# A change to a kernel

A Trainium2 kernel in Tile. Each change is traced through the code before it is run; then its result is given, and at the end why.

## The inputs

From the reference program:

~~~python
D_MODEL = 1024
BATCH = 1
SEQ = 2048
DEPTH = 1
HEAD_DIM = 64
N_Q_HEADS = 8
N_KV_HEADS = 2
Q_PER_KV = N_Q_HEADS // N_KV_HEADS
ATTN_WIDTH = N_Q_HEADS * HEAD_DIM
KV_WIDTH = N_KV_HEADS * HEAD_DIM
WINDOW = 128
ATTN_BLOCK = 128
ROPE_THETA = 10000.0
SSM_HEADS = 8
SSM_HEAD_DIM = 64
SSM_WIDTH = SSM_HEADS * SSM_HEAD_DIM
SSM_GROUPS = 2
HEADS_PER_GROUP = SSM_HEADS // SSM_GROUPS
D_STATE = 128
CONV_WIDTH = 4
CHUNK = 128
CONV_CH = SSM_WIDTH + 2 * SSM_GROUPS * D_STATE
MIX_WIDTH = ATTN_WIDTH + SSM_WIDTH
IN_PROJ = ATTN_WIDTH + 2 * KV_WIDTH + SSM_WIDTH + CONV_CH + SSM_HEADS
D_FF = -(-8 * D_MODEL // (3 * 256)) * 256
N_MOD = 6
EPS = 1e-6
kernel_name = "hymba_swa_sink_ssd_adaln_layer"
~~~

The reference program's inputs, by name, type and shape:

~~~text
x: float32 [1, 2048, 1024]
c: float32 [1, 1024]
positions: int32 [1, 2048]
w_ada: float32 [1, 1024, 6144]
b_ada: float32 [1, 6144]
norm1_w: float32 [1, 1024]
w_in: float32 [1, 1024, 2312]
conv_w: float32 [1, 4, 1024]
conv_b: float32 [1, 1024]
dt_bias: float32 [1, 8]
a_log: float32 [1, 8]
d_skip: float32 [1, 8]
attn_sinks: float32 [1, 8]
ssm_norm_w: float32 [1, 512]
w_out: float32 [1, 1024, 1024]
norm2_w: float32 [1, 1024]
w_gate_up: float32 [1, 1024, 5632]
w_down: float32 [1, 2816, 1024]
final_norm_w: float32 [1024]
~~~

## The kernel

This version passes the check below. Parts that the changes do not touch are left out, as marked.

~~~python
import math
from contextlib import ExitStack
import numpy as np
import concourse.bass as bass
import concourse.tile as tile
from concourse import mybir
from concourse.masks import make_identity
from concourse._compat import with_exitstack
F32 = mybir.dt.float32
F32R = mybir.dt.float32r
I32 = mybir.dt.int32
AF = mybir.ActivationFunctionType
ALU = mybir.AluOpType
P = 128
S = 2048
D = 1024
KT = D // P
T = 512
NB = S // T
NT = T // P
FF = 2816
NF = FF // P
G = 4
# ... lines 24 to 30 stand in the diff
TWO_PI_1 = 6.25
TWO_PI_2 = float((np.float32(2 * math.pi - 6.25).view(np.int32) & np.int32(-4096)).view(np.float32))
# ... lines 33 to 36 left out
def hymba_layer(ctx, tc, xT, crow, pos, wada, vecs, rows, wq, wkv, wz, wx, wo, wgu, wd4, wd2, outT):
    nc = tc.nc
    cst = ctx.enter_context(tc.tile_pool(name="cst", bufs=1))
    wt = ctx.enter_context(tc.tile_pool(name="wt", bufs=1))
    fw = ctx.enter_context(tc.tile_pool(name="fw", bufs=1))
    mixing, projecting = ExitStack(), ExitStack()
    sb = mixing.enter_context(tc.tile_pool(name="mix", bufs=1, side="right"))
    xp = projecting.enter_context(tc.tile_pool(name="mxp", bufs=1))
    ip = projecting.enter_context(tc.tile_pool(name="inp", bufs=1))
    pp = ctx.enter_context(tc.tile_pool(name="pp", bufs=1, space=bass.MemoryType.PSUM))
    dr = ctx.enter_context(tc.tile_pool(name="dr", bufs=1, space=bass.MemoryType.DRAM))
    def big(tag, bufs, dt=F32, pool=sb):
        return pool.tile([P, T], dt, name=tag, tag=tag, bufs=bufs)
    def pair(tag, bufs, dt=F32R, pool=sb):
        two = pool.tile([P, 2, T], dt, name=tag, tag=tag, bufs=bufs)
        return two[:, 0, :], two[:, 1, :]
    def bank(tag, bufs):
        return pp.tile([P, T], F32, name=tag, tag=tag, bufs=bufs)
    def dense():
        return bank("d", 4)
    def side_bank(i):
# ... lines 58 to 63 stand in the diff
        def m1(self):
            return small([P, 2 * P], "m1", self.n1, pool=self.pool)
        def m2(self):
# ... lines 67 to 79 stand in the diff
    nc.sync.dma_start(row, rows.broadcast_to([P, 32]))
    posi = const([P, S // P], "posi", I32, pool=ip)
# ... lines 82 to 86 left out
    ident = const([P, P], "ident", pool=cst)
    make_identity(nc, ident)
    ones = const([P, P], "ones", pool=cst)
# ... lines 90 to 113 left out
    def silu_c(i):
        cs, th = csil[:, i * T:(i + 1) * T], big("s", 3, pool=fw)
        nc.scalar.activation(th, cs, AF.Tanh, scale=0.5)
        nc.vector.scalar_tensor_tensor(cs, th, 1.0, cs, ALU.add, ALU.mult)
    mod = const([P, 48], "mod", pool=cst)
    part = const([P, 48], "part", pool=ip)
    def ada(i, m):
        w = m().rearrange("p h t -> p (h t)").bitcast(F32)
        nc.sync.dma_start(w, wada[i])
        nc.vector.tensor_tensor_reduce(w, w, csil, 0.5, b_ada[:, i:i + 1], ALU.mult, ALU.add, mod[:, i:i + 1])
    def ada_later(i):
        halves = [slice(0, T), slice(T, D)]
# ... lines 126 to 132 stand in the diff
            nc.vector.tensor_tensor_reduce(w, w, csil[:, hs], 0.5, src, ALU.mult, ALU.add, dst)
        yield
    dsh = const([P, 4], "dsh", pool=cst)
    scl1 = const([P, 8], "scl1", pool=ip)
    scl2 = const([P, 8], "scl2", pool=cst)
    sh1, gate1, sh2, gate2 = (mod[:, i * 8:(i + 1) * 8] for i in (0, 2, 3, 5))
    cos = const([P, S // P, HALF], "cos", pool=ip)
    sin = const([P, S // P, HALF], "sin", pool=ip)
    def rope_tables():
        posf = const([P, S // P], "posf", pool=ip)
        nc.vector.tensor_copy(posf, posi)
        ang = big("s", 3, pool=fw)
# ... lines 145 to 151 stand in the diff
            nc.vector.tensor_scalar(k, k, ROUND, turn, ALU.subtract, ALU.subtract)
            nc.vector.scalar_tensor_tensor(r, k, -TWO_PI_1, ang, ALU.mult, ALU.add)
            nc.vector.scalar_tensor_tensor(r, k, -TWO_PI_2, r, ALU.mult, ALU.add)
# ... lines 155 to 160 stand in the diff
        nc.vector.tensor_scalar(a.bitcast(I32), ms.bitcast(I32), 1, None, ALU.logical_shift_right)
        nc.vector.tensor_scalar(y.bitcast(I32), a.bitcast(I32), -1.0, float(0x5F3759DF), ALU.mult, ALU.add)
        if eng is nc.gpsimd:
            eng.tensor_scalar(xh, ms, -0.5, 0.0, ALU.mult, ALU.add)
            for _ in range(3):
                eng.tensor_tensor(a, y, y, ALU.mult)
                eng.tensor_tensor(b, a, xh, ALU.mult)
                eng.tensor_scalar(a, b, 1.0, 1.5, ALU.mult, ALU.add)
                eng.tensor_tensor(y, a, y, ALU.mult)
            return
        for _ in range(3):
# ... lines 172 to 174 left out
    def split(x, into):
        hi, lo = into
        nc.scalar.activation(hi, x, AF.Copy)
        split.last = nc.vector.tensor_tensor(lo, x, hi.bitcast(F32), ALU.subtract)
        return hi, lo
    split_d = {}
    def weight(src, n, key, store):
        two = wt.tile([P, 2, 528], F32R, name="w", tag="w", bufs=SPLIT)
        hi, lo = two[:, 0, :n], two[:, 1, :n]
        if key in split_d:
            nc.sync.dma_start(two[:, :, :n].bitcast(F32), split_d[key])
            return hi, lo
        raw = wt.tile([P, 528], F32, name="raw", tag="raw", bufs=RAW)
        nc.sync.dma_start(raw[:, :n], src)
        nc.scalar.activation(hi, raw[:, :n], AF.Copy)
# ... lines 190 to 197 stand in the diff
        mm3.last = nc.tensor.matmul(out, alo, bhi, start=False, stop=last)
    def square_into(acc, x, first, eng=nc.gpsimd, tmp=tmp):
        if first:
            nc.scalar.activation(acc, x, AF.Square)
        else:
            sq = tmp()[:, 0:x.shape[1]]
            nc.scalar.activation(sq, x, AF.Square)
            eng.tensor_tensor(acc, acc, sq, ALU.add)
    def rstd(acc, eng=nc.vector, st=None):
# ... lines 207 to 212 stand in the diff
        y = small([P, NT], "rstd", 5, pool=cst)[:, 0:n]
        rsqrt(y, ms, n, eng)
        return y
    def spread(y, eng=nc.vector, bc=None):
        dg, n = tmp(), y.shape[1]
        for t in range(n):
            spread.last = eng.tensor_scalar(dg[:, t * P:(t + 1) * P], ident, y[:, t:t + 1], 0.0, ALU.mult, ALU.add)
        bc = (norm_bank() if bc is None else bc)[:, 0:n * P]
        nc.tensor.matmul(bc, ones, dg[:, 0:n * P], start=True, stop=True)
        return bc
    def modulated(x, bc, scale, shift, into):
        h = tmp()
# ... lines 225 to 231 stand in the diff
        load_x.last = nc.sync.dma_start(x, xT[b, d])
        return x
    def halved(two):
        return two[:, 0, :], two[:, 1, :]
# ... lines 236 to 251 stand in the diff
    xs_d = [dr.tile([8, P, T], F32, name=f"xs{b}") for b in range(NB)]
    dt_of = {}
    def staged():
        return small([P, 256], "so", 4, pool=ip)
    def rope(dst, src, heads, gt):
        s4 = src.rearrange("p (h two j) -> p h two j", two=2, j=HALF)
        d4 = dst.rearrange("p (h two j) -> p h two j", two=2, j=HALF)
        tm = big("s", 3, pool=fw)[:, :heads * 64]
        t4 = tm.rearrange("p (h two j) -> p h two j", two=2, j=HALF)
        c = cos[:, gt, :].unsqueeze(1).broadcast_to([P, heads, HALF])
        s = sin[:, gt, :].unsqueeze(1).broadcast_to([P, heads, HALF])
        for i in range(2):
            nc.vector.tensor_tensor(d4[:, :, i, :], s4[:, :, i, :], c, ALU.mult)
# ... lines 265 to 276 stand in the diff
                    ts = slice(t * P, (t + 1) * P)
                    mm3(out, h[k][0][:, ts], h[k][1][:, ts], whi[:, cs], wlo[:, cs],
                        k == 0 and i % per == 0, k == KT - 1 and i % per == per - 1)
            if kp < KT // 2 - 1 and (per == 2 or kp % 2):
                yield
# ... lines 282 to 291 stand in the diff
                        ts = slice(t * P, (t + 1) * P)
                        for c in range(2):
                            cs = slice(e * 256, e * 256 + 256)
                            mm3(qb[t][:, c * 256:c * 256 + 256], h[k][0][:, ts], h[k][1][:, ts],
                                ws[c][0][:, cs], ws[c][1][:, cs], k == 0 and c == 0, k == KT - 1 and c == 1)
                yield
# ... lines 298 to 320 stand in the diff
            ps = dense()
# ... lines 322 to 328 stand in the diff
                    mm3(ps, whi[:, ws], wlo[:, ws], h[k][0], h[k][1], k == 0, k == KT - 1)
            cin = small([P, T + 3], "cin", 2, pool=ip)
            nc.gpsimd.tensor_copy(cin[:, 0:3], halo[:, c, :])
            nc.scalar.copy(cin[:, 3:T + 3], ps)
            nc.gpsimd.tensor_copy(halo[:, c, :], cin[:, T:T + 3])
            cv, th, o = big("s", 3, pool=fw), big("s", 3, pool=fw), big("sx", 2, pool=ip)
            nc.scalar.activation(cv, cin[:, 0:T], AF.Identity, scale=conv_w[:, c, 0:1], bias=conv_b[:, c:c + 1])
            nc.scalar.activation(th, cin[:, 1:1 + T], AF.Copy, scale=conv_w[:, c, 1:2])
            nc.vector.scalar_tensor_tensor(cv, ps, conv_w[:, c, 3:4], cv, ALU.mult, ALU.add)
            nc.vector.scalar_tensor_tensor(th, cin[:, 2:2 + T], conv_w[:, c, 2:3], th, ALU.mult, ALU.add)
# ... lines 339 to 353 stand in the diff
    carry = {"state": None}
    neg_a = const([P, 8], "neg_a")
    k_ring = const([P, 2, 2, 2, P], "k_ring", F32R)
    v_ring = const([P, 4 * 192 + 64], "v_ring", F32R)
    nc.gpsimd.memset(k_ring.bitcast(F32), 0.0)
    nc.gpsimd.memset(v_ring.bitcast(F32), 0.0)
    def steps(b):
        x32 = dt_of[b].rearrange("p t h -> p (t h)")
        scr = tmp()
        u, r, s2, po, av = (scr[:, i * NT * 8:(i + 1) * NT * 8] for i in range(5))
        dt, a = small([P, NT, 8], "dtv", 1), av.rearrange("p (t h) -> p t h", h=8)
        dtf, af = dt.rearrange("p t h -> p (t h)"), a.rearrange("p t h -> p (t h)")
        nc.vector.scalar_tensor_tensor(u, x32, -1.0, x32, ALU.mult, ALU.max)
        nc.scalar.activation(u, u, AF.Exp, scale=-1.0)
        nc.vector.tensor_scalar(r, u, 2.0, None, ALU.add)
        nc.vector.reciprocal(r, r)
        nc.vector.tensor_tensor(u, u, r, ALU.mult)
        nc.vector.tensor_tensor(s2, u, u, ALU.mult)
        nc.vector.tensor_scalar(po, s2, 1.0 / 17, None, ALU.mult)
        for n in (15, 13, 11, 9, 7, 5, 3):
            nc.vector.scalar_tensor_tensor(po, po, 1.0 / n, s2, ALU.add, ALU.mult)
        nc.vector.scalar_tensor_tensor(po, po, 1.0, u, ALU.add, ALU.mult)
        nc.vector.tensor_scalar(u, x32, 0.0, None, ALU.max)
        nc.vector.scalar_tensor_tensor(dtf, po, 2.0, u, ALU.mult, ALU.add)
        nc.vector.tensor_tensor(a, dt, neg_a.unsqueeze(1).broadcast_to([P, NT, 8]), ALU.mult)
        ahi = small([P, NT, 8], "ahi", 1, F32R)
        alo = small([P, NT, 8], "alo", 1)
        nc.vector.tensor_copy(ahi, a)
        nc.vector.tensor_tensor(alo, a, ahi.bitcast(F32), ALU.subtract)
        yield
        ps = bank("st", 1)
        nc.tensor.matmul(ps[:, 0:32], upper, af, start=True, stop=True)
        nc.tensor.matmul(ps[:, 32:64], later, af, start=True, stop=True)
        nc.tensor.matmul(ps[:, 64:96], ones, af, start=True, stop=True)
        ex = small([P, 3, NT, 8], "ex", 1)
        nc.scalar.activation(ex.rearrange("p k t h -> p (k t h)"), ps[:, 0:96], AF.Exp)
        return dt, ahi, alo, ex
# ... lines 391 to 394 left out
    def attentions(b, m):
        late = []
        def values_of(sms, slots, t):
            got = {}
            def turn(j):
                if j % 2 == 0:
                    got["pT"] = [m.m4().rearrange("p h t -> p (h t)").rearrange("p (b j k) -> p b j k", b=4, j=2)
                                 for _ in range(2)]
                transposed(sms[j], got["pT"], len(slots), j % 2)
            def sums(half):
                if half == 0:
# ... lines 406 to 420 stand in the diff
            nc.tensor.transpose(ps[:, 0:P], kv[:, 0:P], ident)
            for r in range(2):
                rs = slice(r * 64, (r + 1) * 64)
                nc.scalar.copy(k_ring[rs, 0, slot, r, :], ps[rs, 0:P])
                nc.vector.tensor_tensor(k_ring[rs, 1, slot, r, :], ps[rs, 0:P],
                                        k_ring[rs, 0, slot, r, :].bitcast(F32), ALU.subtract)
            ps = bank("at", 1)
# ... lines 428 to 432 left out
            nc.vector.scalar_tensor_tensor(qlo, ps, 0.125, qhi.bitcast(F32), ALU.mult, ALU.subtract)
            st = small([P, 4, 8], "ast", 1)
            yield
            sms = []
            for j in range(4):
                if held:
                    held[0](j)
# ... lines 440 to 445 stand in the diff
                    if j == 1:
                        yield
            load_values(kv, slot)
            if held:
                yield
            held = values_of(sms, slots, t)
        for j in range(4):
            held[0](j)
# ... lines 454 to 469 left out
        for i, slot in enumerate(slots):
# ... lines 471 to 493 left out
    def transposed(sm, pT, ns, at):
        ps = bank("at", 1)
# ... lines 496 to 498 left out
        ps = ps[:, :2 * P * ns].rearrange("p (b k) -> p b k", k=P)
        hi, lo = (pT[i][:, 0:2 * ns, at, :] for i in range(2))
        nc.scalar.activation(hi, ps, AF.Copy)
        nc.vector.tensor_tensor(lo, ps, hi.bitcast(F32), ALU.subtract)
    def values(out, pT, slots, half):
        po = bank("am", 1)[:, 0:2 * P]
        for s, slot in enumerate(slots):
            for r in range(2):
                b = 2 * s + r
                vhi, vlo = (v_ring[:, at:at + P] for at in (slot * 192 + r * 64, (2 + slot) * 192 + r * 64))
                phi, plo = (pT[i][:, b].rearrange("p j q -> p (j q)") for i in range(2))
# ... lines 510 to 516 stand in the diff
            hs, u = slice(4 * g, 4 * g + 4), m.m4()
            uhi, ulo = u[:, 0, :], u[:, 1, :]
# ... lines 519 to 532 left out
        def turned(y, o, ts):
            ps = bank("st", 1)
            for c in range(4):
                nc.tensor.transpose(ps[:, c * P:(c + 1) * P], y[:, c * P:(c + 1) * P], ident)
# ... lines 537 to 548 stand in the diff
            ps = bank("st", 1)
            for c in range(4):
                nc.tensor.transpose(ps[:, c * P:(c + 1) * P], x[c], ident)
            xdt, xsd, xdte = m.m2(), m.m2(), m.m2()
# ... lines 553 to 575 left out
            if old is not None:
                y = m.m2()
                yo = bank("st", 1)
# ... lines 579 to 582 left out
                nc.gpsimd.tensor_tensor(y, y, xsd, ALU.add)
# ... lines 584 to 589 stand in the diff
                                 xdte[:, g * 256:(g + 1) * 256], start=True, stop=True)
            new = big("state", 2)
            if old is not None:
                nc.gpsimd.tensor_tensor(by_head(new), by_head(old), bc64(etot), ALU.mult)
                nc.vector.tensor_tensor(new, new, st, ALU.add)
            else:
                nc.vector.tensor_copy(new, st)
# ... lines 597 to 605 left out
            o = m.m2()
            for g in range(2):
                nc.scalar.activation(o[:, g * 256:(g + 1) * 256], y[:, g * 256:(g + 1) * 256], AF.Square,
                                     accum_out=ss[:, g:g + 1])
            nc.vector.tensor_scalar(ss, ss, 1.0 / 256, EPS, ALU.mult, ALU.add)
            rs = small([P, 2], "rs", 2)
            rsqrt(rs, ss, 2, nc.gpsimd, "rss", sb)
            for g in range(2):
                gs = slice(g * 256, (g + 1) * 256)
                nc.scalar.activation(y[:, gs], y[:, gs], AF.Copy, scale=rs[:, g:g + 1])
            out = (y, o, ts)
            yield
# ... lines 618 to 655 stand in the diff
        flip[0] += 1
        eng = nc.vector if flip[0] % 2 else nc.gpsimd
        eng.tensor_tensor(lo, x, hi.bitcast(F32), ALU.subtract)
    def halves(x, eng):
        two = wt.tile([P, 2, 528], F32R, name="w", tag="w", bufs=SPLIT)
        hi, lo = two[:, 0, 0:T], two[:, 1, 0:T]
        nc.scalar.activation(hi, x, AF.Copy)
# ... lines 663 to 668 left out
    def operands(s, ops, bp, bc):
# ... lines 670 to 672 left out
        for k in range(4):
# ... lines 674 to 682 left out
            for name, i, j in (("b11", 0, 0), ("b21", 1, 0), ("b22", 1, 1)):
                hi, lo = ops[name][k]
                nc.scalar.activation(hi, h[i, j], AF.Identity, bias=sh[i])
                nc.vector.scalar_tensor_tensor(lo, h[i, j], sh[i], hi.bitcast(F32), ALU.add, ALU.subtract)
            def keep(name, x):
                hi, lo = ops[name][k]
# ... lines 689 to 756 left out
    def down(b, dn, x_pool):
# ... lines 758 to 762 left out
        for g in range(6):
            n = G if g < 5 else NF - 5 * G
            act = []
            for i in range(n):
                a = tmp()
                nc.sync.dma_start(a, act_d[b // 2][g * G + i, b % 2])
                hi, lo = pair("a", 8, pool=dn)
# ... lines 770 to 772 left out
            def columns(c, ts, w, at, sq=None):
                ps = dense()[:, ts]
                for i in range(n):
                    wc = slice(at + i * P, at + (i + 1) * P)
                    hi, lo = act[i]
# ... lines 778 to 782 left out
            if g < 5:
                for c in range(KT):
                    if g == 0:
                        residual()
                    columns(c, slice(0, T), halves(load_w(wd4[g, c]), nc.gpsimd if c % 2 else nc.vector), 0)
                    if g == 0 and c in (0, 2):
                        norm_of_block_before(b)
                    yield
# ... lines 791 to 797 stand in the diff
                    bc = spread(y, bc=side_bank(3))
                    for d in range(KT):
                        x, o = x2[d][:, ts], tmp()[:, ts]
                        nc.vector.scalar_tensor_tensor(o, x, fw_[:, d:d + 1], bc, ALU.mult, ALU.mult)
                        (nc.scalar if b == NB - 1 and d % 2 else nc.sync).dma_start(outT[b, d][:, ts], o)
                    yield
                for part in range(parts):
                    ts = slice(part * T // parts, (part + 1) * T // parts)
# ... lines 806 to 808 left out
                    if parts > 1:
                        drain(final(ts))
                    else:
                        finish_of[b] = final(ts)
    def norm_of_block_before(b):
        if b - 1 in finish_of:
            with tc.issue_after(mm3.last.ins):
                next(finish_of[b - 1], None)
    def drain(side):
# ... lines 818 to 853 stand in the diff
    def rest_of_ada():
        for i in (*range(16, 24), *range(32, 40), *range(24, 32), *range(40, 48)):
            yield from ada_later(i)
            if i == 39:
                nc.vector.scalar_tensor_tensor(scl2, mod[:, 32:40], 1.0, n2w, ALU.add, ALU.mult)
# ... lines 859 to 873 stand in the diff
            while sides and next(sides[0], sides) is sides:
                sides.pop(0)
    def beside(main, ratio):
        for i, _ in enumerate(main):
            yield i
            tick(ratio)
    def run(main, ratio):
        drain(beside(main, ratio))
    def finish(last):
        while last in sides:
            if next(sides[0], sides) is sides:
                sides.pop(0)
    def both(*gens):
        live = list(gens)
        while live:
            for g in list(live):
                if next(g, g) is g:
                    live.remove(g)
                else:
                    yield
    stepping = {}
# ... lines 895 to 925 stand in the diff
        run(convolved(1, h), MIX)
        run(gated(1, h), MIX)
        mix1 = both(attentions(1, common), ssds(1, stepping[1], extra))
        sides.append(mix1)
        h = nxt
# ... lines 931 to 961 stand in the diff
        for f in range(NF):
            yield from quad(s, f, ops, banks(f))
    with tc.tile_pool(name="b0", bufs=1, reuse_waits="tile") as bp:
        ops = {}
        drain(operands(0, ops, bp, bcs))
        drain(beside(quads(0, ops, lambda f: [dense() for _ in range(4)]), RATIO_UP))
        finish(sides[-1] if sides else None)
    mixing.close()
# ... lines 970 to 976 stand in the diff
            if not sides:
                break
    with tc.tile_pool(name="b1", bufs=1, reuse_waits="tile") as bp:
        ops = {}
        sides.append(operands(1, ops, bp, [spread(y_of[2 + j], bc=side_bank(j)) for j in range(2)]))
        last = sides[-1]
        drain(beside(rest, 0.25))
        finish(last)
        for i, _ in enumerate(quads(1, ops, lambda f: [side_bank(i) if f % 2 else dense() for i in range(4)])):
            if i in (0, 2):
                norm_of_block_before(2)
    drain(down(2, dn, dn))
    x3 = ctx.enter_context(tc.tile_pool(name="x3", bufs=1, reuse_waits="tile"))
    drain(down(3, dn, x3))
_OUTS = [((1, S, D), "float32")]
def _layout(x, c, positions, w_ada, b_ada, norm1_w, w_in, conv_w, conv_b, dt_bias, a_log, d_skip, attn_sinks,
# ... lines 993 to 1015 left out
    wo = w_out[0]
# ... lines 1017 to 1030 left out
def kernel(**inputs):
# ... lines 1032 to 1037 left out
    got = r.results[0]["out_0_dram"]
    return np.ascontiguousarray(got.transpose(0, 3, 1, 2)).reshape(1, S, D)
~~~

## The check

Each version is built for the chip and then run in the instruction-level simulator with its race detector on. The run must end, and the outputs must be finite and agree with the reference within bounds. A version can fail by a data race, a semaphore race, a deadlock, NaN or inf, wrong values, a read of memory that it has not written, or a refusal by the build. The simulator fills memory that was never written with NaN and refuses most reads of bytes that still belong to an earlier tile. Tile gives a tile its slot at its first write; tiles of one tag take their slots in the order in which the code first writes them, while other ready work may be reordered; a deadlock over slots is found when the kernel is built.

## Change 1, to the kernel above

~~~diff
--- before.py
+++ after.py
@@ -24,7 +24,7 @@
 EPS = 1e-6
 NEG = -1e30
 RAW, SPLIT = 5, 6
-TMP, M1, M2, M4 = 9, 3, 8, 4
+TMP, M1, M2, M4 = 8, 3, 8, 4
 MIX, RATIO_UP = 1.1, 0.6
 HALF = 32
 ROPE_THETA = 10000.0
@@ -58,6 +58,8 @@
         return bank(("am", "at", "sm", "st")[i], 1)
     def tmp():
         return big("t", TMP, pool=fw)
+    def sums():
+        return big("acc", 1, pool=fw)
     class tiles:
         def __init__(self, pool, n1, n2, n4):
             self.pool, self.n1, self.n2, self.n4 = pool, n1, n2, n4
@@ -67,13 +69,13 @@
             return big("m2", self.n2, pool=self.pool)
         def m4(self):
             return self.pool.tile([P, 2, T], F32R, name="m4", tag="m4", bufs=self.n4)
-    common, extra = tiles(sb, M1, M2, M4), tiles(xp, 3, 10, 4)
+    common, extra = tiles(sb, M1, M2, M4), tiles(xp, 3, 9, 4)
     def norm_bank():
         return dense()
     def small(shape, name, bufs=2, dt=F32, pool=sb):
         return pool.tile(shape, dt, name=name, tag=name, bufs=bufs)
-    def const(shape, name, dt=F32, pool=sb):
-        return pool.tile(shape, dt, name=name, tag=name, bufs=1)
+    def const(shape, name, dt=F32, pool=sb, bufs=1):
+        return pool.tile(shape, dt, name=name, tag=name, bufs=bufs)
     vec = const([P, 116], "vec", pool=cst)
     nc.sync.dma_start(vec, vecs)
     row = const([P, 32], "row")
@@ -126,7 +128,7 @@
         ws = [big("aw", 2, pool=ip) for _ in halves]
         for w, hs in zip(ws, halves):
             nc.sync.dma_start(w, wada[i, :, hs])
-        for _ in range(3):
+        for _ in range(4):
             yield
         m, pt = mod[:, i:i + 1], part[:, i:i + 1]
         for w, hs, src, dst in zip(ws, halves, (b_ada[:, i:i + 1], pt), (pt, m)):
@@ -145,7 +147,7 @@
         ang3 = ang.rearrange("p (t j) -> p t j", j=HALF)
         nc.vector.tensor_tensor(ang3, posf.unsqueeze(2).broadcast_to([P, S // P, HALF]),
                                 invf.unsqueeze(1).broadcast_to([P, S // P, HALF]), ALU.mult)
-        for dst, turn in ((sin, 0.0), (cos, 0.25)):
+        def one(dst, turn):
             k, r = big("s", 3, pool=fw), big("s", 3, pool=fw)
             nc.vector.tensor_scalar(k, ang, 1.0 / (2 * math.pi), turn, ALU.mult, ALU.add)
             nc.vector.tensor_scalar(k, k, ROUND, None, ALU.add)
@@ -155,6 +157,10 @@
             nc.vector.scalar_tensor_tensor(r, k, -TWO_PI_3, r, ALU.mult, ALU.add)
             nc.vector.tensor_scalar(r, r, PI_IN, -PI_IN, ALU.min, ALU.max)
             nc.scalar.activation(dst.rearrange("p t j -> p (t j)"), r, AF.Sin)
+        one(sin, 0.0)
+        yield
+        one(cos, 0.25)
+        yield
     def rsqrt(y, ms, n, eng=nc.vector, tag="rsq", pool=cst):
         scr = small([P, 3, n], tag, 1, pool=pool)
         a, b, xh = (scr[:, i, :] for i in range(3))
@@ -190,8 +196,52 @@
         nc.gpsimd.tensor_tensor(lo, raw[:, :n], hi.bitcast(F32), ALU.subtract)
         if store:
             split_d[key] = dr.tile([P, 2, n], F32, name="w_" + "_".join(str(k) for k in key))
-            nc.sync.dma_start(split_d[key], two[:, :, :n].bitcast(F32))
+            put(split_d[key], two[:, :, :n].bitcast(F32), 3)
         return hi, lo
+    pending, mixer_phase = [], [True]
+    def put(dst, src, ticks):
+        if mixer_phase[0]:
+            pending.append([ticks, lambda: nc.sync.dma_start(dst, src)])
+        else:
+            nc.sync.dma_start(dst, src)
+    def plan():
+        def query(b):
+            for i in range(8):
+                c, kp = (i % 2, i // 2) if b == 0 else (i // 4, i % 4)
+                yield wq[c][kp], 512, (f"q{c}", kp), b == 1
+        def key_value(b):
+            for i in range(8):
+                yield wkv[i % 4], 528, ("kv", i % 4), b == 1 and i > 3
+        def conv_gate(b):
+            for c in range(8):
+                for half in range(2):
+                    yield wx[c, half], T, ("x", c, half), b == 0
+            for i in range(8):
+                yield wz[i // 4][i % 4], 512, (f"z{i // 4}", i % 4), b == 0
+        def output(b):
+            for c in range(8):
+                for half in range(2):
+                    yield wo[c, half], T, ("o", c, half), b == 0
+        for b in range(3):
+            yield from query(b)
+            yield from key_value(b)
+            yield from conv_gate(b)
+        yield from output(0)
+        yield from query(3)
+        yield from key_value(3)
+        yield from output(1)
+        yield from conv_gate(3)
+    planned, ahead = plan(), []
+    def fetch(n):
+        for _ in range(n):
+            spec = next(planned, None)
+            if spec is not None:
+                ahead.append(weight(*spec))
+    def take_w(n=1):
+        fetch(n - len(ahead))
+        got = [ahead.pop(0) for _ in range(n)]
+        fetch(SPLIT - n - len(ahead))
+        return got
     def mm3(out, ahi, alo, bhi, blo, first, last):
         nc.tensor.matmul(out, ahi, bhi, start=first, stop=False)
         nc.tensor.matmul(out, ahi, blo, start=False, stop=False)
@@ -207,6 +257,8 @@
         st, n = norm_bank() if st is None else st, acc.shape[1] // P
         for t in range(n):
             nc.tensor.matmul(st[:, 2 * t:2 * t + 2], acc[:, t * P:(t + 1) * P], ones[:, 0:2], start=True, stop=True)
+        return root_of(st, n, eng)
+    def root_of(st, n, eng=nc.vector):
         ms = small([P, NT], "ms", 1, pool=cst)[:, 0:n]
         nc.vector.tensor_scalar(ms, st[:, 0:2 * n].rearrange("p (t k) -> p t k", k=2)[:, :, 0], 1.0 / D, EPS,
                                 ALU.mult, ALU.add)
@@ -225,7 +277,7 @@
         nc.vector.scalar_tensor_tensor(h, x, scale, bc, ALU.mult, ALU.mult)
         hi, lo = into
         nc.scalar.activation(hi, h, AF.Identity, bias=shift)
-        nc.vector.scalar_tensor_tensor(lo, h, shift, hi.bitcast(F32), ALU.add, ALU.subtract)
+        modulated.last = nc.vector.scalar_tensor_tensor(lo, h, shift, hi.bitcast(F32), ALU.add, ALU.subtract)
         return hi, lo
     def load_x(b, d):
         x = tmp()
@@ -236,16 +288,28 @@
     def operand():
         return pair("hl", 12, pool=ip)
     def norm1(b, h):
-        acc = tmp()
+        acc, xs = sums(), []
         for d in range(KT):
-            square_into(acc, load_x(b, d), d == 0)
-        yield
+            xs.append(load_x(b, d))
+            yield
+            if d:
+                square_into(acc, xs[d - 1], d == 1)
+        square_into(acc, xs[-1], False)
+        for _ in range(3):
+            yield
         y = rstd(acc)
-        yield
-        bc = spread(y)
+        for _ in range(4):
+            yield
+        bc, ps = const([P, T], "bc", pool=ip, bufs=1), spread(y)
+        nc.scalar.copy(bc, ps)
+        xs = [load_x(b, 0), load_x(b, 1)]
+        yield
+        yield
         for d in range(KT):
-            h.append(modulated(load_x(b, d), bc, scl1[:, d:d + 1], sh1[:, d:d + 1], operand()))
-        yield
+            if d + 2 < KT:
+                xs.append(load_x(b, d + 2))
+            h.append(modulated(xs[d], bc, scl1[:, d:d + 1], sh1[:, d:d + 1], operand()))
+            yield
     q_d = [dr.tile([P, T], F32, name=f"q{t}") for t in range(S // P)]
     z_d = [dr.tile([P, T], F32, name=f"z{t}") for t in range(S // P)]
     kv_d = [dr.tile([P, 2 * P], F32, name=f"kv{t}") for t in range(S // P)]
@@ -265,12 +329,12 @@
             nc.vector.tensor_tensor(t4[:, :, i, :], s4[:, :, 1 - i, :], s, ALU.mult)
         for i, op in ((0, ALU.subtract), (1, ALU.add)):
             nc.gpsimd.tensor_tensor(d4[:, :, i, :], d4[:, :, i, :], t4[:, :, i, :], op)
-    def tokens(b, h, name, srcs, n, toks):
+    def tokens(h, n, toks):
         per = 2 if n == 256 else 1
         banks = [dense() for _ in range(len(toks) // per)]
         plan = [(i, t, banks[i // per][:, i % per * n:i % per * n + n]) for i, t in enumerate(toks)]
         for kp in range(KT // 2):
-            whi, wlo = weight(srcs[kp], 2 * n, (name, kp), b == (0 if name[0] == "z" else 1) and toks[-1] == NT - 1)
+            (whi, wlo), = take_w()
             for e in range(2):
                 k, cs = 2 * kp + e, slice(e * n, (e + 1) * n)
                 for i, t, out in plan:
@@ -282,10 +346,9 @@
         return [(t, out) for _, t, out in plan]
     def queries(b, h):
         if b == 0:
-            qb = [dense() for _ in range(NT)]
+            qb = [side_bank(2), side_bank(3), dense(), dense()]
             for kp in range(KT // 2):
-                ws = first_ws[kp] if kp < len(first_ws) else [weight(wq[c][kp], 512, (f"q{c}", kp), False)
-                                                              for c in range(2)]
+                ws = take_w(2)
                 for e in range(2):
                     k = 2 * kp + e
                     for t in range(NT):
@@ -298,23 +361,23 @@
             for t, ps in enumerate(qb):
                 q = extra.m2()
                 rope(q, ps, 8, t)
-                nc.sync.dma_start(q_d[t], q)
+                put(q_d[t], q, 1)
             return
         for part in range(2):
-            for t, ps in (yield from tokens(b, h, f"q{part}", wq[part], 256, range(NT))):
+            for t, ps in (yield from tokens(h, 256, range(NT))):
                 q = staged()
                 rope(q, ps, 4, b * NT + t)
-                nc.sync.dma_start(q_d[b * NT + t][:, part * 256:part * 256 + 256], q)
+                put(q_d[b * NT + t][:, part * 256:part * 256 + 256], q, 1)
             yield
     def keys_values(b, h):
         dt_of[b] = small([P, NT, 8], "dt", 3)
         for half in range(2):
-            for t, ps in (yield from tokens(b, h, "kv", wkv, 264, (2 * half, 2 * half + 1))):
+            for t, ps in (yield from tokens(h, 264, (2 * half, 2 * half + 1))):
                 kv = staged()
                 rope(kv[:, 0:P], ps[:, 0:P], 2, b * NT + t)
                 nc.scalar.copy(kv[:, P:2 * P], ps[:, P:2 * P])
                 nc.vector.tensor_tensor(dt_of[b][:, t, :], ps[:, 2 * P:2 * P + 8], dt_bias, ALU.add)
-                nc.sync.dma_start(kv_d[b * NT + t], kv)
+                put(kv_d[b * NT + t], kv, 1)
             yield
     def convolved(b, h):
         for c in range(8):
@@ -322,7 +385,7 @@
             for half in range(2):
                 if half:
                     yield
-                whi, wlo = weight(wx[c, half], T, ("x", c, half), b == 0)
+                (whi, wlo), = take_w()
                 for i in range(4):
                     k = 4 * half + i
                     ws = slice(i * P, (i + 1) * P)
@@ -339,15 +402,15 @@
             nc.gpsimd.tensor_tensor(cv, cv, th, ALU.add)
             nc.scalar.activation(th, cv, AF.Tanh)
             nc.vector.scalar_tensor_tensor(o, th, 1.0, cv, ALU.add, ALU.mult)
-            nc.sync.dma_start(xs_d[b][c], o)
+            put(xs_d[b][c], o, 2)
             yield
     def gated(b, h):
         for part in range(2):
-            for t, ps in (yield from tokens(b, h, f"z{part}", wz[part], 256, range(NT))):
+            for t, ps in (yield from tokens(h, 256, range(NT))):
                 z, th = staged(), big("s", 3, pool=fw)[:, 0:256]
                 nc.scalar.activation(th, ps, AF.Tanh, scale=0.5)
                 nc.vector.scalar_tensor_tensor(z, th, 1.0, ps, ALU.add, ALU.mult)
-                nc.sync.dma_start(z_d[b * NT + t][:, part * 256:part * 256 + 256], z)
+                put(z_d[b * NT + t][:, part * 256:part * 256 + 256], z, 1)
             yield
     spill = [dr.tile([8, P, T], F32, name=f"mix{b}") for b in range(NB)]
     mid = [dr.tile([8, P, T], F32, name=f"mid{b}") for b in range(NB)]
@@ -406,15 +469,19 @@
                     got["out"] = m.m2()
                 values(got["out"], got["pT"], slots, half)
                 if half:
-                    nc.sync.dma_start(spill[b][0:4, :, t * P:(t + 1) * P].rearrange("c p t -> p c t"),
-                                      got["out"].rearrange("p (c t) -> p c t", c=4))
+                    put(spill[b][0:4, :, t * P:(t + 1) * P].rearrange("c p t -> p c t"),
+                        got["out"].rearrange("p (c t) -> p c t", c=4), 2)
             return turn, sums
-        held = None
+        def load(t):
+            q, kv = m.m2(), m.m1()
+            nc.sync.dma_start(kv, kv_d[b * NT + t])
+            nc.sync.dma_start(q, q_d[b * NT + t])
+            return q, kv
+        held, nxt = None, load(0)
+        yield
+        yield
         for t in range(NT):
-            gt = b * NT + t
-            q, kv = m.m2(), m.m1()
-            nc.sync.dma_start(kv, kv_d[gt])
-            nc.sync.dma_start(q, q_d[gt])
+            gt, (q, kv) = b * NT + t, nxt
             slot = gt % 2
             slots = [slot] if gt == 0 else [1 - slot, slot]
             ps = bank("am", 1)
@@ -440,6 +507,8 @@
                 sms.append(scores(m, st, qhi, qlo, slots, j))
                 if j == 3:
                     probabilities(st, sms, slots)
+                if j == 2 and t + 1 < NT:
+                    nxt = load(t + 1)
                 yield
                 if held and j % 2:
                     held[1](j // 2)
@@ -510,7 +579,15 @@
                 mm3(po, vhi, vlo, phi, plo, b == 0, b == 2 * len(slots) - 1)
         nc.scalar.copy(out[:, half * 2 * P:(half + 1) * 2 * P], po)
     def ssds(b, stepping, m):
+        def load(t):
+            xl, z = m.m4().bitcast(F32).rearrange("p h t -> p (h t)").rearrange("p (c t) -> p c t", c=8), m.m2()
+            nc.sync.dma_start(xl, xs_d[b][:, :, t * P:(t + 1) * P].rearrange("c p t -> p c t"))
+            nc.sync.dma_start(z, z_d[b * NT + t])
+            return xl, z
         dt, ahi, alo, ex = yield from stepping
+        nxt = load(0)
+        yield
+        yield
         ub = upper.unsqueeze(1).broadcast_to([P, 4, P])
         dst, out = spill[b], None
         def factors(t, g):
@@ -537,12 +614,10 @@
             o3 = o.rearrange("p (c t) -> p c t", c=4)
             for c in range(4):
                 nc.scalar.activation(o3[:, c, :], ps[:, c * P:(c + 1) * P], AF.Copy, scale=snw[:, c:c + 1])
-            nc.sync.dma_start(dst[4:8, :, ts].rearrange("c p t -> p c t"), o3)
+            put(dst[4:8, :, ts].rearrange("c p t -> p c t"), o3, 2)
         for t in range(NT):
             ts = slice(t * P, (t + 1) * P)
-            xl, z = m.m4().bitcast(F32).rearrange("p h t -> p (h t)").rearrange("p (c t) -> p c t", c=8), m.m2()
-            nc.sync.dma_start(xl, xs_d[b][:, :, ts].rearrange("c p t -> p c t"))
-            nc.sync.dma_start(z, z_d[b * NT + t])
+            xl, z = nxt
             x = [xl[:, c, :] for c in range(8)]
             ecs, edte, etot = (ex[:, i, t, :] for i in range(3))
             u = factors(t, 0)
@@ -584,6 +659,8 @@
             else:
                 y = xsd
             yield
+            if t + 1 < NT:
+                nxt = load(t + 1)
             st = bank("st", 1)
             for g in range(2):
                 nc.tensor.matmul(st[:, g * 256:(g + 1) * 256], btok[:, g * P:(g + 1) * P],
@@ -618,38 +695,37 @@
         yield
         turned(*out)
         yield
-    def out_proj(b, y_of, into, bank_of, norm=None):
-        mix = []
+    def mixed(b, c, into):
+        m = tmp()
+        nc.sync.dma_start(m, spill[b][c])
+        return split(m, into)
+    def out_proj(b, y_of, mix, bank_of, weights, norm):
+        acc = sums()
         for c in range(KT):
-            m = tmp()
-            nc.sync.dma_start(m, spill[b][c])
-            mix.append(split(m, into(c)))
-            if c % 4 == 3:
-                yield
-        acc = tmp()
-        for c in range(KT):
-            ps = bank_of(c)
+            ps, x = bank_of(c), tmp()
+            nc.sync.dma_start(x, xT[b, c])
             for half in range(2):
                 if half:
                     yield
-                whi, wlo = weight(wo[c, half], T, ("o", c, half), b == 0)
+                whi, wlo = weights(c, half)
                 for i in range(4):
                     k = 4 * half + i
                     ws = slice(i * P, (i + 1) * P)
                     mm3(ps, whi[:, ws], wlo[:, ws], mix[k][0], mix[k][1], k == 0, k == KT - 1)
-            x = tmp()
-            nc.sync.dma_start(x, xT[b, c])
             nc.vector.scalar_tensor_tensor(x, ps, gate1[:, c:c + 1], x, ALU.mult, ALU.add)
-            nc.sync.dma_start(mid[b][c], x)
+            put(mid[b][c], x, 1)
             square_into(acc, x, c == 0)
             yield
-        def root():
-            y_of[b] = rstd(acc, st=norm and norm())
-        if norm is None:
-            pending.append([4, root])
-        else:
-            root()
-        yield
+        norm(lambda bank: y_of.__setitem__(b, rstd(acc, st=bank)))
+    def out_proj_later(b, y_of, pool):
+        mix = []
+        for c in range(KT):
+            mix.append(mixed(b, c, pair("mo", 8, pool=pool)))
+            if c % 4 == 3:
+                yield
+        yield from out_proj(b, y_of, mix, lambda c: side_bank(c % 2),
+                            lambda c, half: weight(wo[c, half], T, ("o", c, half), False),
+                            lambda root: root(side_bank(2)))
     act_d = [dr.tile([NF, 2, P, T], F32, name=f"act{s}") for s in range(2)]
     flip = [0]
     def lower(lo, x, hi):
@@ -791,7 +867,7 @@
             else:
                 ws = [halves(load_w(wd2[c]), nc.gpsimd if c % 2 else nc.vector) for c in range(4)]
                 parts = 2 if b == NB - 1 else 1
-                acc = tmp()
+                acc = sums()
                 def final(ts):
                     y = rstd(acc[:, ts], st=side_bank(2))
                     yield
@@ -818,36 +894,42 @@
         for _ in side:
             pass
     def first_norm():
-        accs, h, x0, ws = [tmp(), tmp()], [], [], []
+        accs, h, x0, tables = [tmp(), tmp()], [], [], rope_tables()
+        next(tables)
+        for i in range(2):
+            silu_c(i)
         for d in range(KT):
             x = extra.m2()
             x0.append(x)
-            last_load = nc.sync.dma_start(x, xT[0, d])
-        for d in range(2):
-            ada(8 + d, common.m4)
-            ada(d, extra.m4)
+            nc.sync.dma_start(x, xT[0, d])
         for d in range(KT):
             square_into(accs[d % 2], x0[d], d < 2, nc.vector)
         acc = accs[0]
         nc.vector.tensor_tensor(acc, acc, accs[1], ALU.add)
         st = side_bank(0)
-        y = rstd(acc, st=st)
+        for t in range(NT):
+            nc.tensor.matmul(st[:, 2 * t:2 * t + 2], acc[:, t * P:(t + 1) * P], ones[:, 0:2], start=True, stop=True)
+        next(tables)
+        ada(8, common.m4)
+        ada(0, extra.m4)
+        fetch(2)
+        y = root_of(st, NT)
         bc = spread(y, bc=side_bank(1))
+        ada(9, common.m4)
         for d in range(KT):
             nc.vector.scalar_tensor_tensor(scl1[:, d:d + 1], mod[:, 8 + d:9 + d], 1.0, n1w[:, d:d + 1],
                                            ALU.add, ALU.mult)
             h.append(modulated(x0[d], bc, scl1[:, d:d + 1], sh1[:, d:d + 1], operand()))
+            if d + 1 < KT:
+                ada(1 + d, extra.m4)
             if d + 2 < KT:
                 ada(10 + d, common.m4)
-                ada(2 + d, extra.m4)
-            if d % 2 == 0 and d < 6:
-                ws.append([weight(wq[c][d // 2], 512, (f"q{c}", d // 2), False) for c in range(2)])
-        return h, last_load, ws
+            if d in (1, 3):
+                fetch(2)
+        return h
     with tc.manual_schedule(engines={mybir.EngineType.PE, mybir.EngineType.DVE, mybir.EngineType.SP}):
-        for i in range(2):
-            silu_c(i)
-        h, last_load, first_ws = first_norm()
-        rope_tables()
+        h = first_norm()
+        first_done = mm3.last = modulated.last
     nc.scalar.activation(neg_a, a_log, AF.Exp)
     nc.vector.tensor_scalar(neg_a, neg_a, -1.0, None, ALU.mult)
     nc.vector.tensor_scalar(vec[:, 72:112], vec[:, 72:112], 0.5, None, ALU.mult)
@@ -859,15 +941,16 @@
             if i == 31:
                 nc.vector.tensor_tensor(dsh, sh2[:, 4:8], sh2[:, 0:4], ALU.subtract)
         nc.vector.tensor_scalar(gate2, gate2, 0.5, None, ALU.mult)
-    y_of, sides, due, pending, ada_rest = {}, [], [0.0], [], []
+    y_of, sides, due, background = {}, [], [0.0], []
     def tick(ratio):
         for entry in list(pending):
             entry[0] -= 1
             if entry[0] == 0:
                 pending.remove(entry)
                 entry[1]()
-        if ada_rest:
-            next(ada_rest[0], None)
+        for g in list(background):
+            if next(g, g) is g:
+                background.remove(g)
         due[0] += ratio
         while due[0] >= 1.0:
             due[0] -= 1.0
@@ -895,31 +978,32 @@
     def prepared(b):
         stepping[b] = steps(b)
         next(stepping[b])
-    def norm_ahead(b, at):
+    def norm_ahead(b):
         h = []
-        g = norm1(b, h)
-        next(g)
-        pending.extend([[n, lambda: next(g)] for n in at])
+        background.append(norm1(b, h))
         return h
-    def take(g, n):
-        for _ in range(n):
-            next(g)
-    with tc.manual_schedule(engines={mybir.EngineType.PE}):
-        run(queries(0, h), 0)
-        with tc.issue_after(last_load.ins):
-            nxt = norm_ahead(1, (17, 21))
-        rest = rest_of_ada()
-        ada_rest.append(rest)
-        run(keys_values(0, h), 0)
-        prepared(0)
+    def loads(b, mix, turns, into):
+        for cs in turns:
+            for c in cs:
+                mix.append(mixed(b, c, into(c)))
+            yield
+    def out_now(b, mix):
+        yield from out_proj(b, y_of, mix, lambda c: dense(), lambda c, half: take_w()[0],
+                            lambda root: pending.append([4, lambda: root(dense())]))
+    with tc.manual_schedule(engines={mybir.EngineType.PE, mybir.EngineType.SP}):
+        with tc.issue_after(first_done.ins):
+            run(queries(0, h), 0)
+            nxt = norm_ahead(1)
+            background.append(rest_of_ada())
+            run(keys_values(0, h), 0)
+            prepared(0)
         att = attentions(0, common)
         sides.append(att)
         run(convolved(0, h), 0.5)
         run(gated(0, h), 0.5)
         sides[:] = [both(att, ssds(0, stepping[0], extra))]
         mix0 = sides[0]
-        h = nxt
-        nxt = norm_ahead(2, (16, 22))
+        h, nxt = nxt, norm_ahead(2)
         run(queries(1, h), MIX)
         run(keys_values(1, h), MIX)
         prepared(1)
@@ -931,31 +1015,32 @@
         run(queries(2, h), MIX)
         run(keys_values(2, h), MIX)
         prepared(2)
-        nxt = norm_ahead(3, (16, 22))
+        nxt = norm_ahead(3)
         run(convolved(2, h), MIX)
         finish(mix0)
-        out = out_proj(0, y_of, lambda c: operand(), lambda c: dense())
-        g = gated(2, h)
-        take(g, 4)
-        for _ in range(4):
-            tick(MIX)
-        take(out, 2)
-        run(g, MIX)
-        run(out, MIX)
+        mix = []
+        background.append(loads(0, mix, [[0], [1], [2], [3], [], [4, 5], [6, 7]], lambda c: operand()))
+        run(gated(2, h), MIX)
+        run(out_now(0, mix), MIX)
         h = nxt
-        run(queries(3, h), MIX)
-        out = out_proj(1, y_of, lambda c: operand() if c % 2 else halved(extra.m4()), lambda c: dense())
         finish(mix1)
-        sides.append(attentions(2, common))
-        take(out, 2)
+        mix, att = [], attentions(2, common)
+        background.append(loads(1, mix, [[], [0], [1], [2], [3], [4], [5], [6], [7]],
+                                lambda c: operand() if c % 2 else halved(extra.m4())))
+        run(queries(3, h), 0)
+        sides.append(att)
         run(keys_values(3, h), 0.5)
         prepared(3)
-        run(out, 0.5)
+        run(out_now(1, mix), 0.5)
         run(convolved(3, h), 0.5)
         bcs = [spread(y_of[b], bc=side_bank(2 + b)) for b in range(2)]
         run(gated(3, h), 0.5)
-        drain(rest)
-        finish(sides[0] if sides else None)
+        while background or pending:
+            tick(0)
+        finish(att)
+        while pending:
+            tick(0)
+    mixer_phase[0] = False
     sides.extend([attentions(3, common), ssds(2, stepping[2], common), ssds(3, stepping[3], common)])
     projecting.close()
     def quads(s, ops, banks):
@@ -970,7 +1055,7 @@
     dn = ctx.enter_context(tc.tile_pool(name="dn", bufs=1, side="right", reuse_waits="tile"))
     with tc.tile_pool(name="op", bufs=1, reuse_waits="tile") as op:
         for b in (2, 3):
-            sides.append(out_proj(b, y_of, lambda c: pair("mo", 8, pool=op), lambda c: side_bank(c % 2), lambda: side_bank(2)))
+            sides.append(out_proj_later(b, y_of, op))
         drain(beside(down(0, dn, dn), 0.36))
         rest = down(1, dn, dn)
         for _ in beside(rest, 0.8):
~~~

### Trace

1. Hunks in order.
- Constants: `TMP` 9→8 (tag "t"). New `sums()`: tag "acc", one slot. `extra` m2 10→9. `const` gains `bufs`.
- `ada_later`: 4 yields.
- `rope_tables` becomes a generator.
- `weight` stores through `put`, which defers a DMA by ticks. New `plan`, `fetch`, `take_w` prefetch into tag "w" (6 slots).
- `root_of` split out; `modulated.last` recorded.
- `norm1`: generator with early loads, `acc` from `sums()`, `bc` copied to SBUF.
- `tokens`, `queries`, `convolved` use `take_w`; `qb` uses "sm", "st", two "d"; stores go through `put`.
- `attentions`, `ssds`: `load(t)` prefetch, deferred `spill` stores.
- `out_proj` takes `mix`, `weights`, `norm`; `out_proj_later` added; `down` uses `sums()`.
- `first_norm` reordered; `tick` advances `background`; SP joins `manual_schedule`; main sequence rewritten.

2. Does `plan` match the takes? Consumers run q, kv, conv, gate for blocks 0 to 2 (8+8+16+8), then `out_now(0)` 16, q3, kv3, `out_now(1)`, conv3, gate3. The plan has that order. For b==0, `c, kp = (i % 2, i // 2)` suits `take_w(2)`. Every key is fetched again at least 16 specs after its storing fetch; the closest is `("kv", ·)`, stored at b==1, `i > 3`, and reread 40 specs on. The 3-tick store is traced long before.

3. Tag "w". `first_norm` fetches 2+2+2 = 6. The first `take_w(2)` pops 2 and calls `fetch(6-2-4)` = 0. The second pops 2, and `fetch(2)` takes the slots of the first pair, whose matmuls are traced. With n=1 there are 1 held and 5 ahead: 6. A stored tile is fetched at take j, popped at j+5, and its slot is wanted at j+6; with at most two takes a tick, six takes span at least 3 ticks, so the store precedes the reuse.

4. Tag "so" (4 slots), `put(..., 1)`. `queries` and `gated` fill 4 tiles and yield; the tick fires all 4 stores before the next `staged()`. For b==0, `queries` returns with 4 stores pending on `extra.m2` tiles; the first tick of `keys_values(0)` fires them, and `load(0)` of `att` comes after that run.

5. Tag "sx" (2 slots), `put(..., 2)`: each c gives two ticks, so the store of c fires in the middle of c+1, before c+2 writes. The store of c=7 fires in the first tick of `gated`; `ssds(0)` starts later.

6. Are deferred `spill` stores traced before they are read? In `tick`, `pending` is served first, then `background`. `ssds` ends with `turned(*out)`, `yield`, so its last `put(dst[4:8, :, ts]..., 2)` comes one step before exhaustion. `finish` calls `next` without ticking, so a put made inside `finish(mix0)` still holds 2.
- Block 0, `gated(2)`: tick 1 leaves 1 and loads c=0; tick 2 fires the store, then loads c=1; c=4 loads at tick 6, so the SSD rows are safe.
- The attention rows 0:4 are the tight case: c=0 loads at tick 1. This is safe only if the last attention put has fired. `att` (block 0) had a head start of 16+8 ticks at 0.5, about 12 steps (`tokens` with per=2 yields 3 times, plus 1, so 8 ticks in `gated`). Count the side steps before `finish(mix0)`: q1 8, kv1 4 (per=1 yields at kp=1 only, plus 1, twice), conv1 16, gate1 8, q2 8, kv2 4, conv2 16: 64 ticks × 1.1 = 70 steps of `both`, each yielded step advancing one generator, so about 35 for `att`, 47 in all. The printed yields per t are: 1, then 4, 1 more at j==1, 1 at `if held`: about 7, so 28 plus 2 plus a tail. It ends well before `finish(mix0)`.

7. Block 1. `mix1 = both(attentions(1), ssds(1))` waits behind `mix0`. If `mix0` lasts to `finish(mix0)`, `mix1` gets gate2 8 plus `out_now(0)` 16 ticks = 26 steps, 13 each, and both finish inside `finish(mix1)` with no ticks. All puts of that stretch hold 2. Then `loads(1)` has turns `[[], [0], ...]`: tick 1 loads nothing, tick 2 fires the stores and then loads c=0. The empty first turn closes the read order.

8. The tiles held by those pending puts: do they exhaust tags during `finish`? Attention `got["out"]` uses `common.m2` (8 slots). Up to 4 outs held, plus two q tiles: 6 of 8; other m2 uses in lines 428 to 493 are left out. SSD `o` uses `extra.m2` (9 slots): per t the printed lines have z, next z, xdt, xsd, xdte, y, o = 7, plus the previous `(y, o)` until `turned`. During `finish` the `o` of each turned t stays held: up to 2 before the last trip. At t=3, in the printed lines: o0 and o1 held, (y2, o2) live until turned, z3, xdt, xsd, xdte = 8; y3 comes after `turned` frees y2, so 8 again, and o3 = 9 at most. There is no next z at t=3. At t=2, in the printed lines: o0, (y1, o1), z2, three = 7; y2 comes after `turned` frees y1, so 7 again, z3 = 8, o2 = 9 at most; xdt's release point is in lines left out. The count reaches the limit with nothing printed above it. A tenth tile that is an SP load traced before the store that frees its slot, on a queue now in manual order, would be a cycle.

9. Tag "hl" (12 slots). `norm1(1)` has 8+3+4+2 = 17 yields, so it writes h1[0] at tick 18 of kv0 4, conv0 16, gate0 8. h0 holds 8; 4 are free (ticks 18 to 21). h1[4] at tick 22 needs h0[0], last read in gate0 part 1, kp 0, traced after tick 24. The ScalarE write of `hi` is traced earlier, yet ScalarE is not in the manual set, so it may be postponed. Its `x` loads on SP: 8 "t" slots; `modulated` writes `h = tmp()` first, freeing x, but each stalled h holds a slot. Ticks 22 to 25 stall 4 h tiles, with 2 to 3 x tiles: within 8. Part 1's weights need SP, ScalarE and GpSimd only. `norm1(2)` starts at q1: tick 18 falls in conv1, h2[4] at tick 22, while h1[0] is freed in gate1 part 1, tick 33. Four h tiles stay held in "t", and the last x load is at tick 23; 4 slots remain for `steps` and sides. PE needs only the matmuls of `rstd` and `bc`, traced earlier.

10. Tag "acc" (1 slot). `norm1(3)` uses it in conv2 ticks 2 to 12, before `out_now(0)`. Its root fires 4 ticks into q3; `out_now(1)` comes later. Late phase: `down(0)` g=5 writes `acc` and keeps it until `final(0)`, deferred to the g=0, c=0 of `down(1)`. `out_proj_later(2)` needs 2+16 steps, at 0.36 over 40 ticks = 14 steps. It writes `acc` at c=0 and its `rstd` is traced only at exhaustion, step 19. `down(0)` reaches g=5 after tick 40 and writes its own `acc` next; g=5's yields are left out, at most about 8 ticks, 3 steps. So `down(0)`'s `acc` waits for block 2's release: legal if reordered, since this phase is outside `manual_schedule`. Then `out_proj_later(3)`'s `acc` waits on `final(0)`, traced in `down(1)`. Meanwhile each `square_into` of `down(0)` writes `sq` in "t" in code order and cannot be released; about 7 such tiles pile up, while `out_proj(2)`'s c=7 still needs `x = tmp()` and its own `sq`, written later in code. With 8 slots: its loaded x plus 7 held `sq` leave none for the `sq` that must finish block 2's `acc`. `out_proj(2)` at step 14 has done c=5; steps 15 to 17 interleave, and c=7's square at step 18 comes after at least 48 ticks. If g=5 gives 8 ticks (48 in all), all 7 `sq` precede it; x7 and 7 `sq` fill 8 slots, and block 2's `sq` waits for ever. The `sq` call and yields sit in lines 778 to 782 and 806 to 808, left out.

11. Weighing. Data order closes in steps 4 to 7. The slot counts in steps 8 and 10 reach their limits, and step 10 shows two live users of a one-slot tag with the smaller "t" ring between them. The forecast is a slot deadlock found at build, resting partly on yields not printed.

Verdict before the run: it deadlocks (chance of passing: 36 in 100).

### Result

The version deadlocked.

~~~text
DeadlockException: Deadlock detected!
Tile dtv_4521 (needed by I-4538, InstTensorScalarPtr from kernel.py::440) is waiting for a slot of tag 'dtv' (without tag= or offset=, a tile's tag is its name) of pool 'mix' (bufs=1); all of that tag's slots are held by dtv_2725.
Tile cin_7899 (needed by I-7900, InstTensorCopy from kernel.py::394) is waiting for a slot of tag 'cin' (without tag= or offset=, a tile's tag is its name) of pool 'inp' (bufs=2); all of that tag's slots are held by cin_7726, cin_7797.
Tile hl_5723 (needed by I-5726, InstActivation from kernel.py::183) is waiting for a slot of tag 'hl' (without tag= or offset=, a tile's tag is its name) of pool 'inp' (bufs=12); all of that tag's slots are held by hl_5296, hl_5341, hl_5346, hl_5404, hl_5409, hl_5480, hl_5485, hl_5562, hl_5635, hl_5640, hl_5645, hl_5718.
If the tiles on a line above must be live at the same time, raise bufs= for their tag or give some of them another tag.
  line 1121, in kernel: build(nc, arrays)
  line 1114, in build: with tile.TileContext(nc, schedule_with_timeline_sim=True) as tc:
~~~

## Why change 1 failed

Another version passed the same check. Against the failing version (the hunks that bear on the fault; 6 others are left out):

~~~diff
--- before.py
+++ after.py
@@ -287,7 +287,7 @@
         return two[:, 0, :], two[:, 1, :]
     def operand():
         return pair("hl", 12, pool=ip)
-    def norm1(b, h):
+    def norm1(b, h, free):
         acc, xs = sums(), []
         for d in range(KT):
             xs.append(load_x(b, d))
@@ -302,14 +302,16 @@
             yield
         bc, ps = const([P, T], "bc", pool=ip, bufs=1), spread(y)
         nc.scalar.copy(bc, ps)
-        xs = [load_x(b, 0), load_x(b, 1)]
-        yield
-        yield
-        for d in range(KT):
-            if d + 2 < KT:
-                xs.append(load_x(b, d + 2))
-            h.append(modulated(xs[d], bc, scl1[:, d:d + 1], sh1[:, d:d + 1], operand()))
-            yield
+        for half in range(2):
+            while free[0] <= half:
+                yield
+            xs = [load_x(b, 4 * half + i) for i in range(4)]
+            yield
+            for i in range(4):
+                d = 4 * half + i
+                h.append(modulated(xs[i], bc, scl1[:, d:d + 1], sh1[:, d:d + 1], operand()))
+                if i % 2:
+                    yield
     q_d = [dr.tile([P, T], F32, name=f"q{t}") for t in range(S // P)]
     z_d = [dr.tile([P, T], F32, name=f"z{t}") for t in range(S // P)]
     kv_d = [dr.tile([P, 2 * P], F32, name=f"kv{t}") for t in range(S // P)]
@@ -699,8 +709,7 @@
         m = tmp()
         nc.sync.dma_start(m, spill[b][c])
         return split(m, into)
-    def out_proj(b, y_of, mix, bank_of, weights, norm):
-        acc = sums()
+    def out_proj(b, y_of, mix, bank_of, weights, acc, norm):
         for c in range(KT):
             ps, x = bank_of(c), tmp()
             nc.sync.dma_start(x, xT[b, c])
@@ -725,7 +734,7 @@
                 yield
         yield from out_proj(b, y_of, mix, lambda c: side_bank(c % 2),
                             lambda c, half: weight(wo[c, half], T, ("o", c, half), False),
-                            lambda root: root(side_bank(2)))
+                            big("acc", 1, pool=pool), lambda root: root(side_bank(2)))
     act_d = [dr.tile([NF, 2, P, T], F32, name=f"act{s}") for s in range(2)]
     flip = [0]
     def lower(lo, x, hi):
@@ -974,54 +983,55 @@
                     live.remove(g)
                 else:
                     yield
-    stepping = {}
-    def prepared(b):
-        stepping[b] = steps(b)
-        next(stepping[b])
-    def norm_ahead(b):
-        h = []
-        background.append(norm1(b, h))
-        return h
+    def norm_ahead(b, halves):
+        h, free = [], [halves]
+        background.append(norm1(b, h, free))
+        return h, free
+    def gated_freeing(b, h, free, ratio):
+        for i in beside(gated(b, h), ratio):
+            if i == 5:
+                free[0] = 2
     def loads(b, mix, turns, into):
         for cs in turns:
             for c in cs:
                 mix.append(mixed(b, c, into(c)))
             yield
     def out_now(b, mix):
-        yield from out_proj(b, y_of, mix, lambda c: dense(), lambda c, half: take_w()[0],
+        yield from out_proj(b, y_of, mix, lambda c: dense(), lambda c, half: take_w()[0], sums(),
                             lambda root: pending.append([4, lambda: root(dense())]))
     with tc.manual_schedule(engines={mybir.EngineType.PE, mybir.EngineType.SP}):
         with tc.issue_after(first_done.ins):
             run(queries(0, h), 0)
-            nxt = norm_ahead(1)
+            nxt, free = norm_ahead(1, 1)
             background.append(rest_of_ada())
             run(keys_values(0, h), 0)
-            prepared(0)
         att = attentions(0, common)
         sides.append(att)
         run(convolved(0, h), 0.5)
-        run(gated(0, h), 0.5)
-        sides[:] = [both(att, ssds(0, stepping[0], extra))]
+        gated_freeing(0, h, free, 0.5)
+        sides[:] = [both(att, ssds(0, extra))]
         mix0 = sides[0]
-        h, nxt = nxt, norm_ahead(2)
+        h, (nxt, free) = nxt, norm_ahead(2, 1)
         run(queries(1, h), MIX)
         run(keys_values(1, h), MIX)
-        prepared(1)
         run(convolved(1, h), MIX)
-        run(gated(1, h), MIX)
-        mix1 = both(attentions(1, common), ssds(1, stepping[1], extra))
+        gated_freeing(1, h, free, MIX)
+        mix1 = both(attentions(1, common), ssds(1, extra))
         sides.append(mix1)
         h = nxt
         run(queries(2, h), MIX)
         run(keys_values(2, h), MIX)
-        prepared(2)
-        nxt = norm_ahead(3)
+        nxt, free = norm_ahead(3, 0)
         run(convolved(2, h), MIX)
         finish(mix0)
         mix = []
         background.append(loads(0, mix, [[0], [1], [2], [3], [], [4, 5], [6, 7]], lambda c: operand()))
         run(gated(2, h), MIX)
+        free[0] = 1
         run(out_now(0, mix), MIX)
+        free[0] = 2
+        while len(nxt) < KT:
+            tick(0)
         h = nxt
         finish(mix1)
         mix, att = [], attentions(2, common)
~~~

Tag "hl" (`pair("hl", 12, pool=ip)`) gets two writers during `gated(2, h)`. `norm1(3)` passes 8+3+4+2 = 17 yields and `convolved(2, h)` gives 16 ticks, so block 3's `operand()` tiles start at the second tick of `gated`, one per tick. `loads(0, mix, [[0], [1], [2], [3], [], [4, 5], [6, 7]], ...)` draws from the same tag. The code order is mix0, h0, mix1, h1, mix2, h2, mix3, h3, h4, mix4, mix5, h5: twelve tiles, matching the spacing of hl_5296 to hl_5718. hl_5723, written in `split`, is then mix6.

The rule is the check's: tiles of one tag are first written in code order. A mix slot frees only at c=7 of `out_proj`, which PE's manual order puts behind c=0's read of mix6. Block 3's tiles stay until `gated(3, h)`. So no slot frees. The `dtv` and `cin` lines are likely consequences.

In the original, `take(out, 2)` wrote all eight mix tiles after tick 20, before `norm_ahead(3, (16, 22))` wrote h at tick 22.

The repair cures it: `norm_ahead(3, 0)` with `while free[0] <= half` holds block 3 back, `free[0] = 1` after `gated(2, h)` gives 8+4 = 12, and `free[0] = 2` follows `out_now(0, mix)`.

On a chip. The build stops while the instructions are being ordered, so no program exists and nothing reaches a chip.

The trace in hindsight. The deadlock was reached by a wrong cause. Step 11 blamed "acc" and "t"; the message lists neither. Step 9 counted "hl" for blocks 1 and 2 and skipped block 3, where `loads(0, ...)` shares the tag.

False: step 2, "the closest is `("kv", ·)` ... reread 40 specs on": kv is 36 on, and `("o", c, half)` is closest at 32. Step 10, "conv2 ticks 2 to 12": `acc` is first written at tick 3.

Steps 8 and 10 rested on left-out lines. Step 10's fault is not run separately; the passing version lacks it, since `out_proj_later` takes `big("acc", 1, pool=pool)`.

To carry over. When a change turns writers into generators advanced per tick, list tick by tick every writer of a shared tag, for every block, and check that the tiles written before the first possible release fit in `bufs`.
